# A change to a kernel

A Trainium2 kernel in raw Bass. Each change is traced through the code before it is run; then its result is given, and at the end why.

## The inputs

From the reference program:

~~~python
D_MODEL = 1024
BATCH = 1
SEQ = 1024
DEPTH = 1
HEAD_DIM = 64
A_GROUPS = ((128, 1), (512, 4), (2048, 16))
A_HEADS = 4
A_QKV_COLS = len(A_GROUPS) * 3 * A_HEADS * HEAD_DIM
A_OUT = A_HEADS * HEAD_DIM
B_Q_HEADS = 8
B_KV_HEADS = 2
B_GROUP = B_Q_HEADS // B_KV_HEADS
B_WINDOW = 128
B_Q_COLS = B_Q_HEADS * HEAD_DIM
B_KV_COLS = B_KV_HEADS * HEAD_DIM
M_HEADS = 4
M_HEAD_DIM = 128
M_Q_COLS = M_HEADS * M_HEAD_DIM
MEM_LEN = 256
IN_SPLITS = (A_QKV_COLS,
             A_QKV_COLS + B_Q_COLS,
             A_QKV_COLS + B_Q_COLS + B_KV_COLS,
             A_QKV_COLS + B_Q_COLS + 2 * B_KV_COLS)
IN_COLS = IN_SPLITS[-1] + M_Q_COLS
N_BRANCH = 3
D_FF = 2816
CONV_WIDTH = 3
ROPE_THETA = 500000.0
ROPE_DIM_FRAC = 4
BLOCK = 128
EPS = 1e-6
kernel_name = 'hybrid_dilated_swa_memory_convffn'
_drawn_inputs = setup_inputs
def setup_inputs(seed: int = 0) -> dict:
    key = jax.random.key(seed)
    ks = jax.random.split(key, 32)
    f32 = jnp.float32
    L = DEPTH
    def w(k, shape, fan_in):
        return jax.random.normal(k, shape, f32) * (fan_in ** -0.5)
    def gain(k, shape):
        return 1.0 + 0.02 * jax.random.normal(k, shape, f32)
    positions = (jax.random.randint(ks[2], (BATCH, 1), 0, 1024, dtype=jnp.int32)
                 + jnp.arange(SEQ, dtype=jnp.int32)[None, :])
    return {
        'x': jax.random.normal(ks[0], (BATCH, SEQ, D_MODEL), f32),
        'mem': jax.random.normal(ks[1], (BATCH, MEM_LEN, D_MODEL), f32),
        'positions': positions,
        'attn_norm': gain(ks[3], (L, D_MODEL)),
        'w_in': w(ks[4], (L, D_MODEL, IN_COLS), D_MODEL),
        'a_q_norm': gain(ks[5], (L, len(A_GROUPS), HEAD_DIM)),
        'a_k_norm': gain(ks[6], (L, len(A_GROUPS), HEAD_DIM)),
        'b_q_norm': gain(ks[7], (L, HEAD_DIM)),
        'b_k_norm': gain(ks[8], (L, HEAD_DIM)),
        'b_sinks': jax.random.normal(ks[9], (L, B_Q_HEADS), f32),
        'mem_norm': gain(ks[10], (L, D_MODEL)),
        'w_mem_kv': w(ks[11], (L, D_MODEL, 2 * M_Q_COLS), D_MODEL),
        'm_q_norm': gain(ks[12], (L, M_HEAD_DIM)),
        'm_k_norm': gain(ks[13], (L, M_HEAD_DIM)),
        'w_o_a': w(ks[14], (L, A_OUT, D_MODEL), A_OUT),
        'w_o_b': w(ks[15], (L, B_Q_COLS, D_MODEL), B_Q_COLS),
        'w_o_m': w(ks[16], (L, M_Q_COLS, D_MODEL), M_Q_COLS),
        'w_gate': w(ks[17], (L, D_MODEL, N_BRANCH * D_MODEL), D_MODEL),
        'b_gate': 0.01 * jax.random.normal(ks[18], (L, N_BRANCH * D_MODEL), f32),
        'w_out': w(ks[19], (L, D_MODEL, D_MODEL), D_MODEL),
        'ffn_norm': gain(ks[20], (L, D_MODEL)),
        'w_up': w(ks[21], (L, D_MODEL, 2 * D_FF), D_MODEL),
        'conv_w': w(ks[22], (L, CONV_WIDTH, 2 * D_FF), CONV_WIDTH),
        'conv_b': 0.01 * jax.random.normal(ks[23], (L, 2 * D_FF), f32),
        'w_down': w(ks[24], (L, D_FF, D_MODEL), D_FF),
    }
def setup_inputs(seed=0):
    import zlib
    import numpy as np
    out = dict(_drawn_inputs(seed))
    spreads = {}
    factors = {'attn_norm': 8.0,
     'a_q_norm': 8.0,
     'a_k_norm': 8.0,
     'b_q_norm': 8.0,
     'b_k_norm': 8.0,
     'b_sinks': 55.203,
     'mem_norm': 8.0,
     'm_q_norm': 8.0,
     'm_k_norm': 8.0,
     'b_gate': 33.767,
     'ffn_norm': 10.677,
     'conv_b': 20.917}
    for name, (base, spread) in spreads.items():
        noise = np.random.default_rng([zlib.crc32(name.encode()), seed]).standard_normal(out[name].shape)
        drawn = base * np.exp(spread * noise) if base else spread * noise
        out[name] = jnp.asarray(drawn.astype(out[name].dtype))
    for name, factor in factors.items():
        out[name] = (out[name] * factor).astype(out[name].dtype)
    return out
~~~

## The kernel

This version passes the check below. Parts that the changes do not touch are left out, as marked.

~~~python
import math
from collections import namedtuple
from contextlib import ExitStack
import concourse.bass as bass
import numpy as np
from concourse import mybir
F32 = mybir.dt.float32
F32R = mybir.dt.float32r
I32 = mybir.dt.int32
ALU = mybir.AluOpType
ACT = mybir.ActivationFunctionType
AX = mybir.AxisListType
# ... lines 13 to 18 left out
HALF = ROT // 2
# ... lines 20 to 91 left out
def layer(nc, x, mem, positions, attn_norm, w_in, a_q_norm, a_k_norm, b_q_norm, b_k_norm, b_sinks,
          mem_norm, w_mem_kv, m_q_norm, m_k_norm, w_o_a, w_o_b, w_o_m, w_gate, b_gate, w_out,
          ffn_norm, w_up, conv_w, conv_b, w_down, out):
    S, D = x.shape[1], x.shape[2]
    NT, NK = S // P, D // P
# ... lines 97 to 102 left out
    with ExitStack() as whole:
# ... lines 104 to 125 left out
        x1, spare = attn_out[:, 0:NT, :], attn_out[:, NT:NT + 2, :]
# ... lines 127 to 131 left out
        with ExitStack() as middle:
            taps = sb("taps", [P, 4, 2 * FF // P], ctx=middle)
            bias = sb("gate_bias", [P, 3 * NK], ctx=middle)
            x1_stats = sb("x1_stats", [P, NK + 2 * NT], ctx=middle)
            f_in = [sem(f"f_in{b}") for b in range(4)]
            out_done, x1_done, m_lo, h_lo, h_last, taps_ready = (
                sem(n) for n in ("out_done", "x1_done", "m_lo", "h_lo", "h_last", "taps_ready"))
# ... lines 139 to 157 left out
            ffn = feed_forward(nc, sem, w_up, w_down, out_t, ps, act_hi, act_lo, attn_out, attn_lo, staging, taps, ffn_area,
                               late_slot, f_hi, f_lo, t_all, f_in, out_done, x1_done, m_lo, h_lo, h_last, taps_ready)
            gates_and_outputs(nc, x_t, w_gate, b_gate, w_o_a, w_o_b, w_o_m, w_out, ffn_norm, conv_w, conv_b, w_up, ps,
                              act_hi, act_lo, ident, half_power, attn_out, attn_hi, attn_lo, first_gate, first_gate_in,
                              g_raw, g_hi, g_lo, gate, bias, gates_dram, o_raw, o_hi, o_lo, merged, wo_raw, wo,
                              x1, x1_stats, spare, ffn_area, taps, f_in, out_done, x1_done, m_lo, h_lo, h_last, taps_ready, ffn)
# ... lines 164 to 174 left out
def input_projections(nc, x_t, mem_t, positions, attn_norm, w_in, a_q_norm, a_k_norm, b_q_norm, b_k_norm,
                      b_sinks, mem_norm, w_mem_kv, m_q_norm, m_k_norm, w_gate, w_raw, first_gate, first_gate_in, stats_dram, factor_dram, ps, act_hi, act_lo,
                      ident, ident_ready, half_power, attn_out, gathered_odd):
    NK, S = act_hi.shape[1], act_hi.shape[2]
    NX = 10
    inv_d = 1.0 / (NK * P)
    with ExitStack() as ctx:
# ... lines 182 to 266 left out
        def x_split(eng, n):
            eng.wait_ge(x_lo_even, (n + 1) // 2)
            eng.wait_ge(x_lo_odd, n // 2)
# ... lines 270 to 274 left out
        def x_low(eng, n):
            eng.wait_ge(x_hi, n + 1)
            hi, lo, c = (mem_hi, mem_lo, n) if n < 2 else (act_hi, act_lo, n - 2)
            eng.tensor_tensor(lo[:, :, c * P:(c + 1) * P], x_slot[n].rearrange("p (k n) -> p k n", n=P),
                              hi[:, :, c * P:(c + 1) * P].bitcast(F32), ALU.subtract
                              ).then_inc(x_lo_odd if n % 2 else x_lo_even, 1)
        def w_split(eng, n):
            on_pool, on_dve = low_count(n)
            eng.wait_ge(w_lo_pool, on_pool)
            if on_dve:
                eng.wait_ge(w_lo_dve, on_dve)
        def w_low(eng, n):
            na, nb = STAGES[n // 8][4:6]
            eng.wait_ge(w_hi_done, n + 1)
            eng.tensor_tensor(w_lo[:, n % 8, 0:na + nb], raw(n)[:, 0:na + nb],
                              w_hi[:, n % 8, 0:na + nb].bitcast(F32), ALU.subtract
# ... lines 291 to 298 left out
        def gather_from(eng, j):
            if not strided(j - 1):
                eng.wait_ge(x_hi, NX)
                x_split(eng, NX)
            eng.wait_ge(proj_done, j - 1)
        def v_wait(eng, j):
            before = units_before(j - RK + 2)
            if before:
                eng.wait_ge(pv_done, before)
# ... lines 308 to 397 left out
        def _(pool):
# ... lines 399 to 414 left out
            def x_rms(n):
                pool.wait_ge(x_sq, n + 1)
                link(pool.tensor_scalar(row_rstd[:, n:n + 1], row_sums[:, n:n + 1], inv_d, EPS, ALU.mult, ALU.add))
# ... lines 418 to 422 left out
            def norm_and_rope(j):
# ... lines 424 to 430 left out
                link(pool.tensor_scalar(head_rstd[:, i % 2, 0:nh], head_ss[:, i % 2, 0:nh], 1.0 / dh, EPS,
                                        ALU.mult, ALU.add))
# ... lines 433 to 457 left out
                pool.tensor_tensor(buf[:, :, 0:ROT], rope_a[:, 0:nh, :], rope_b[:, 0:nh, :],
                                   ALU.add).then_inc(roped, 1)
# ... lines 460 to 609 left out
        def _(dve):
# ... lines 611 to 625 left out
            def angles():
# ... lines 627 to 629 left out
                link(dve.tensor_reduce(parity[:, 1:2], prob[:, 1, 1, 0:64], AX.X, ALU.add))
                link(dve.tensor_scalar(parity[:, 0:1], parity[:, 1:2], -1.0, MASKED, ALU.mult, ALU.add))
# ... lines 632 to 645 left out
            def reduce_angles():
# ... lines 647 to 651 left out
                link(dve.tensor_scalar(turns[:, 0, :], angle[:, 0, :], 1.0 / two_pi, 0.25, ALU.mult, ALU.add))
                link(dve.tensor_scalar(turns[:, 0, :], turns[:, 0, :], magic, None, ALU.add))
                link(dve.tensor_scalar(turns[:, 1, :], angle[:, 1, :], 1.0 / two_pi, magic, ALU.mult, ALU.add))
                link(dve.tensor_scalar(turns[:, :, :], turns[:, :, :], -magic, None, ALU.add))
                for part in (part1, part2, part3):
                    link(dve.scalar_tensor_tensor(out=angle[:, :, :], in0=turns[:, :, :], scalar=-part, in1=angle[:, :, :],
                                                  op0=ALU.mult, op1=ALU.add))
                link(dve.tensor_scalar(angle[:, 0, :], angle[:, 0, :], math.pi / 2, None, ALU.add))
# ... lines 660 to 671 left out
            def sum_squares(j):
# ... lines 673 to 680 left out
                dve.tensor_reduce(head_ss[:, i % 2, 0:nh], square[:, 0:nh * dh].rearrange("p (h d) -> p h d", d=dh),
                                  AX.X, ALU.add).then_inc(ss_done, 1)
# ... lines 683 to 726 left out
            def minima(n):
# ... lines 728 to 739 left out
                for e in range(2):
                    low, _ = unit_stats(n, e)
                    start = START_MIN if kind == "A" else neg_sink[:, u + 4 * e:u + 4 * e + 1]
                    ins = dve.tensor_tensor_reduce(prob[:, n % RP, e, c0:256].rearrange("p (b n) -> p b n", n=P),
                                                   scores[:, e, c0:256].rearrange("p (b n) -> p b n", n=P), mask, 1.0, start,
                                                   ALU.add, ALU.min, low)
# ... lines 746 to 748 left out
                if kind == "B":
                    dve.wait_ge(min_done, n + 1)
                    dve.tensor_tensor(small[:, n % RP, 4:6], small[:, n % RP, 0:2], neg_sink[:, u:u + 5:4],
                                      ALU.subtract).then_inc(sink_gap, 1)
            def divide(n):
# ... lines 754 to 759 left out
                if kind == "B":
                    dve.wait_ge(sink_exp, count_b(n) + 1)
                    link(dve.tensor_tensor(small[:, n % RP, 6:8], total, small[:, n % RP, 4:6], ALU.add))
# ... lines 763 to 783 left out
            def merge_factors():
# ... lines 785 to 794 left out
                for g in range(3):
                    ins = dve.tensor_tensor(e[:, g], mx, lows[g], ALU.subtract)
# ... lines 797 to 802 left out
                link(dve.tensor_tensor(total, f[:, 0], f[:, 1], ALU.add))
                link(dve.tensor_tensor(total, total, f[:, 2], ALU.add))
# ... lines 805 to 810 left out
            def merge_use(m):
# ... lines 812 to 828 left out
                dve.tensor_tensor(dst, dst, src, ALU.add).then_inc(group_added, 1)
# ... lines 830 to 1047 left out
def gates_and_outputs(nc, x_t, w_gate, b_gate, w_o_a, w_o_b, w_o_m, w_out, ffn_norm, conv_w, conv_b, w_up, ps,
                      act_hi, act_lo, ident, half_power, attn_out, attn_hi, attn_lo, first_gate, first_gate_in,
                      g_raw, g_hi, g_lo, gate, bias, gates_dram, o_raw, o_hi, o_lo, merged, wo_raw, wo,
                      x1, x1_stats, spare, staged, taps, f_in, out_done, x1_done, m_lo, h_lo, h_last, taps_ready, ffn):
    NT, NK, D = x1.shape[1], act_hi.shape[1], x1.shape[2]
    NG, UN, NS = BR * NK, 2 * BR, 2 * NK
# ... lines 1054 to 1057 left out
    HALF = [slice(0, 512), slice(512, 1024)]
    with ExitStack() as ctx:
        def sem(name):
            return ctx.enter_context(nc.semaphore(name))
        gain, sums, rstd = x1_stats[:, 0:NK], x1_stats[:, NK:NK + NT], x1_stats[:, NK + NT:NK + 2 * NT]
# ... lines 1063 to 1071 left out
        res_in = [sem(f"res_in{t}") for t in range(NT // 2)]
# ... lines 1073 to 1076 left out
        SUMS = [(t, 0) for t in range(4)] + [(t, 1) for t in range(4)] + [(t, h) for t in range(4, NT) for h in range(2)]
# ... lines 1078 to 1081 left out
        def wait_g_low(eng, n):
            if n == 0:
                eng.wait_ge(g_lo_first, 1)
            else:
                eng.wait_ge(g_lo_done, n)
        def wo_free(eng, n):
            eng.wait_ge(out_summed, UN * (NK - 1) + (2 if n < 2 else 4 if n < 6 else UN))
            if n >= 10:
                eng.wait_ge(added, 4 * NK)
            if WO_SLOT[n] == 0:
                eng.wait_ge(m_lo, NK)
        block = ctx.enter_context(nc.Block())
        @block.sync
        def _(sp):
# ... lines 1096 to 1144 left out
            for n in range(NS):
# ... lines 1146 to 1148 left out
                if 6 <= n < 6 + NT:
# ... lines 1150 to 1159 left out
            for t in range(NT):
# ... lines 1161 to 1164 left out
        def _(act):
# ... lines 1166 to 1221 left out
            for t in range(NT):
# ... lines 1223 to 1232 left out
            act.wait_ge(x1_turned, NT)
            act.activation(taps[:].rearrange("p j n -> p (j n)"), ps[:, 0, 0:4 * TAPS], ACT.Copy).then_inc(taps_ready, 1)
            high(NT - 1)
            ffn.scalar(act)
        @block.gpsimd
        def _(pool):
            def low_o_weights(f, b):
                i0, tiles = O_TILES[b]
                pool.wait_ge(o_hi_done, BR * f + b + 1)
                pool.tensor_tensor(o_lo[:, i0:i0 + tiles, :], o_raw[:, i0:i0 + tiles, :],
                                   o_hi[:, i0:i0 + tiles, :].bitcast(F32), ALU.subtract).then_inc(o_lo_done, 1)
            def low_merged(f):
                pool.wait_ge(m_hi, f + 1)
                pool.tensor_tensor(act_lo[:, f, :], merged[:, f, :], act_hi[:, f, :].bitcast(F32), ALU.subtract).then_inc(m_lo, 1)
            def low_w_out(n):
                pool.wait_ge(wo_hi_done, n + 1)
                pool.tensor_tensor(wo[:, WO_SLOT[n], 1, :], wo_raw[:, n % NRAW_O, :],
                                   wo[:, WO_SLOT[n], 0, :].bitcast(F32), ALU.subtract).then_inc(wo_lo_done, 1)
            for n in range(1, NG):
                pool.wait_ge(g_hi_done, n + 1)
                pool.tensor_tensor(g_lo[:, n % 3], g_raw[:, n % 2], g_hi[:, n % 3].bitcast(F32), ALU.subtract).then_inc(g_lo_done, 1)
# ... lines 1254 to 1266 left out
            def low(t):
                pool.wait_ge(h_hi, t + 1)
                pool.tensor_tensor(act_lo[:, :, t * P:(t + 1) * P], staged[:, t % 2, :].rearrange("p (k n) -> p k n", n=P),
                                   act_hi[:, :, t * P:(t + 1) * P].bitcast(F32), ALU.subtract).then_inc(h_lo, 1)
            for t in range(NT):
                pool.wait_ge(x1_sq, t + 1)
                pool.tensor_scalar(rstd[:, t:t + 1], sums[:, t:t + 1], 1.0 / D, EPS, ALU.mult, ALU.add).then_inc(x1_rs, 1)
# ... lines 1274 to 1281 left out
        def _(dve):
            dve.wait_ge(g_hi_done, 1)
            dve.tensor_tensor(g_lo[:, 0], first_gate, g_hi[:, 0].bitcast(F32), ALU.subtract).then_inc(g_lo_first, 1)
            for i in range(AT):
                dve.wait_ge(attn_hi_done, i + 1)
                dve.tensor_tensor(attn_lo[:, i, :], attn_out[:, i, :], attn_hi[:, i, :].bitcast(F32), ALU.subtract
                                  ).then_inc(attn_lo_done, 1)
            def weigh(f, b, half):
                at = UN * f + 2 * b + half
                if half == 0:
                    dve.wait_ge(gate_in[b], 16 * (f + 1))
                dve.wait_ge(out_summed, at + 1)
                dst = merged[:, f, HALF[half]] if b == 0 else gate[:, b, HALF[half]]
                dve.tensor_tensor(dst, ps[:, 4 + at % 4, :], gate[:, b, HALF[half]], ALU.mult).then_inc(weighed, 1)
            def add(f, b, half):
# ... lines 1297 to 1300 left out
                dve.tensor_tensor(dst, dst, gate[:, b, HALF[half]], ALU.add).then_inc(added, 1)
            for f in range(NK):
                for b in range(BR):
                    for half in range(2):
                        weigh(f, b, half)
                        if b >= 1 and half == 1:
                            add(f, b, 0)
                            add(f, b, 1)
            def gained(t):
                dve.wait_ge(x1_turned, t + 1 + (t == NT - 1))
# ... lines 1311 to 1314 left out
            for n, (t, half) in enumerate(SUMS):
                if half == 0:
                    dve.wait_ge(res_in[t // 2], 32)
                dve.wait_ge(out_done, n + 1)
                dst = x1[:, t, half * 512:(half + 1) * 512]
                dve.tensor_tensor(dst, ps[:, n % 4, :], dst, ALU.add).then_inc(x1_done, 1)
# ... lines 1321 to 1326 left out
            gained(NT - 1)
            t = NT - 1
            dve.wait_ge(h_hi, t + 1)
            dve.tensor_tensor(act_lo[:, :, t * P:(t + 1) * P], staged[:, t % 2, :].rearrange("p (k n) -> p k n", n=P),
                              act_hi[:, :, t * P:(t + 1) * P].bitcast(F32), ALU.subtract).then_inc(h_last, 1)
            ffn.vector(dve)
        @block.tensor
        def _(pe):
# ... lines 1335 to 1346 left out
            for f in range(NK):
                for b in range(BR):
# ... lines 1349 to 1351 left out
                    for half in range(2):
                        at = UN * f + 2 * b + half
                        if at >= 4:
                            pe.wait_ge(weighed, at - 3)
                        for i in range(tiles):
                            for m, (w, a) in enumerate(((o_hi, attn_hi), (o_hi, attn_lo), (o_lo, attn_hi))):
                                ins = pe.matmul(ps[:, 4 + at % 4, :], w[:, i0 + i, :], a[:, t0 + i, HALF[half]],
# ... lines 1359 to 1367 left out
            def share(n, k):
# ... lines 1369 to 1373 left out
                if k == NK - 1:
                    ins.then_inc(out_done, 1)
# ... lines 1376 to 1381 left out
            for n in range(4, 2 * NT):
# ... lines 1383 to 1393 left out
            pe.wait_ge(x1_done, 2 * NT - 3)
# ... lines 1395 to 1398 left out
            turn(NT - 1)
            ffn.tensor(pe)
FeedForward = namedtuple("FeedForward", "store_x1 first_high first_low sync scalar gpsimd vector tensor_first tensor")
def feed_forward(nc, sem, w_up, w_down, out_t, ps, act_hi, act_lo, attn_out, attn_lo, staging, taps, ffn_area, late_slot,
                 f_hi, f_lo, t_all, f_in, out_done, x1_done, m_lo, h_lo, h_last, taps_ready):
    NK, S, NT = act_hi.shape[1], act_hi.shape[2], 8
    FT = w_down.shape[1] // P
    H = S // 2
    HALF = [slice(0, H), slice(H, S)]
    z_dram = nc.dram_tensor("z", (FT, P, S), F32, kind="Internal").ap()
    x1_dram = nc.dram_tensor("x1_kept", (NT, P, S), F32, kind="Internal").ap()
    w_hi_done, w_lo_done, s_added, p_done = (sem(n) for n in ("fw_hi_done", "fw_lo_done", "s_added", "p_done"))
# ... lines 1411 to 1417 left out
    sums_raw = ffn_area[:, 6:8, :].rearrange("p a (b n) -> p (a b) n", b=2)
    z_raw = sums_raw
    s1, u2, u3 = (staging[:, i * H:(i + 1) * H] for i in range(3))
    conv = attn_out[:, NT:NT + 2, :]
# ... lines 1422 to 1427 left out
    PLAIN = 2
    GROUPS = [[(0, 0), (1, 0), (0, 1), (1, 1)], [(0, 0), (0, 1), (1, 0), (1, 1)]]
    GROUP_BANK = [[1, 2, 3, 0], [4, 5, 6, 7]]
    A11, A12, A22, S1, S2, S3, S4 = range(7)
    P1, P6, P5, P2, P7, P4, P3 = range(7)
    def done(p, i):
        return 4 * p + i + 1 if p < PLAIN else 4 * PLAIN + 7 * (p - PLAIN) + i + 1
    CAST_ORDER = {0: ("tile0", "tile1"), 1: ("A1", "A22", "A21"), 2: ("S2", "S34", "A1", "S1", "A22")}
    LATER = ("S12", "A1", "A22", "S34")
    def cast_count(p, part):
        if p < 3:
            return sum(len(CAST_ORDER[m]) for m in range(p)) + CAST_ORDER[p].index(part) + 1
        return sum(len(CAST_ORDER[m]) for m in range(3)) + 4 * (p - 3) + LATER.index(part) + 1
    def raw_tile(p, e):
        return ffn_area[:, 2 + 2 * (p % 2) + e, :]
    def wait_raw(eng, p, e):
        eng.wait_ge(f_in[2 * (p % 2) + e], 16 * (p // 2 + 1))
    def copied_count(p):
        return 4 * PLAIN + p - PLAIN + 1
    U2, C11, U3, U4, C22, C21, C12 = range(1, 8)
    LAST_READ = {P6: U2, P5: C22, P2: C11, P7: U3, P4: C21, P3: C12}
    def summed_count(p, which):
        return 7 * (p - PLAIN) + which
    def bank_of(p, i):
        return (7 * (p - PLAIN) + i) % 8
    def bank(p, i):
        return ps[:, bank_of(p, i), :]
    def bank_read(eng, p, i):
        if i == P1:
            eng.wait_ge(copied, copied_count(p))
        else:
            eng.wait_ge(summed, summed_count(p, LAST_READ[i]))
    PARTS = {"tile0": (0, 0, S), "tile1": (1, 0, S), "A1": (0, 0, S), "A21": (1, 0, H), "A22": (1, H, S)}
    PLACE = {"A1": (A11, A12), "A22": (A22, A22), "A21": (S1, S1), "S1": (S1, S1), "S2": (S2, S2), "S12": (S1, S2),
             "S34": (S3, S4)}
    def part_source(p, part):
        if part in PARTS:
            e, lo, hi = PARTS[part]
            return raw_tile(p, e)[:, lo:hi]
        a, b = PLACE[part]
        return sums_raw[:, a - S1:b - S1 + 1, :].rearrange("p a n -> p (a n)")
    def part_place(p, part, parts, first):
        if p == 0:
            return first[:, PARTS[part][0], :]
        a, b = PLACE[part]
        return parts[:, a:b + 1, :].rearrange("p a n -> p (a n)")
    def wd_slot(k):
        if k < 3:
            return attn_lo[:, 2 * k, :], attn_lo[:, 2 * k + 1, :]
        if k < 9:
            j, m = (k - 3) // 2, (k - 3) % 2
            return tuple(t_all[:, j, w, 2 * m:2 * m + 2, :].rearrange("p a n -> p (a n)") for w in range(2))
        if k < 17:
            return act_hi[:, k - 9, :], act_lo[:, k - 9, :]
        if k < 20:
            i = 2 * (k - 17)
            return tuple(f[:, i:i + 2, :].rearrange("p a n -> p (a n)") for f in (f_hi, f_lo))
        if k == 20:
            return late_slot[:, 0, :], late_slot[:, 1, :]
        return attn_lo[:, 8, :], attn_lo[:, 9, :]
    def wd_free(eng, k):
        if k < 3:
            eng.wait_ge(t_lo_done, 8)
        elif k < 9:
            eng.wait_ge(p_done, done(FT - 1, P7))
        elif k < 20:
            eng.wait_ge(p_done, done(FT - 1, P3))
        elif k == 20:
            eng.wait_ge(tapped, 4 * FT)
        else:
            eng.wait_ge(z_out, 16 * FT)
    def wd_raw(k):
        return ffn_area[:, 2 + k % 4, :]
    WD_LOADS = [6, 6, 5, 5]
    def z_place_free(eng, m):
        if m >= 2:
            h, k = (m - 2) // FT, (m - 2) % FT
            if k < FT - 2:
                eng.wait_ge(k_done, (FT - 2) * h + k + 1)
            else:
                eng.wait_ge(y_done, 8 * (h + 1))
    def kept(t):
        return ffn_area[:, 2 + t, :]
    BANK = [(bank_of(FT - 1, 0) - 1 + i) % 8 for i in range(8)]
    def store_x1(sp, t):
        sp.dma_start(x1_dram[t], attn_out[:, t, :]).then_inc(x1_out, 16)
    def sync(sp):
        def load_up(p):
            last = {0: "tile1", 1: "A21"}
            sp.wait_ge(w_lo_done, cast_count(p - 2, last.get(p - 2, "A22")))
            for e in range(2):
                load_w_up(sp, w_up, ffn_area, p, e, f_in)
        def store_z(p):
            sp.wait_ge(z_done, p + 1)
            sp.dma_start(z_dram[p], conv[:, 0, :]).then_inc(z_out, 16)
        def load_wd(k):
            if k < 4:
                sp.wait_ge(w_lo_done, cast_count(FT - 2 + k // 2, "A22"))
            else:
                sp.wait_ge(wd_lo_done, k - 3)
            sp.dma_start(wd_raw(k), w_down[0, k * P:(k + 1) * P, :]).then_inc(f_in[k % 4], 16)
        def load_z(m):
            h, k = m // FT, m % FT
            sp.wait_ge(z_out, 16 * (k + 1))
            if m < 4:
                sp.wait_ge(w_lo_done, cast_count(FT - 1, "S34"))
            else:
                sp.wait_ge(z_lo_done, m - 3)
            sp.dma_start(z_raw[:, m % 4, :], z_dram[k, :, HALF[h]]).then_inc(z_in[m % 4], 16)
        def load_kept(h, t):
            if h == 0:
                sp.wait_ge(wd_lo_done, 4 * (WD_LOADS[t] - 1) + t + 1)
            else:
                sp.wait_ge(stored, 16 * 8)
            sp.dma_start(kept(t), x1_dram[4 * h + t]).then_inc(f_in[t], 16)
        def store_out(h, i):
            t, half = i // 2, i % 2
            sp.wait_ge(y_added, 8 * h + i + 1)
            sp.dma_start(out_t[4 * h + t][:, HALF[half]], kept(t)[:, HALF[half]]).then_inc(stored, 16)
        load_up(2)
        load_up(3)
        store_z(0)
        sp.wait_ge(x1_out, 16 * NT)
        for p in range(4, FT):
            load_up(p)
            store_z(p - 3)
        store_z(FT - 3)
        for k in range(2):
            load_wd(k)
        for m in range(2):
            load_z(m)
        for k in range(2, 4):
            load_wd(k)
        store_z(FT - 2)
        for m in range(2, 4):
            load_z(m)
        store_z(FT - 1)
        for k in range(4, FT):
            load_wd(k)
            load_z(k)
        for t in (2, 3, 0, 1):
            load_kept(0, t)
        for m in range(FT, FT + 4):
            load_z(m)
        for i in range(8):
            store_out(0, i)
        for m in range(FT + 4, 2 * FT):
            load_z(m)
            if m == FT + 8:
                for t in range(4):
                    load_kept(1, t)
        for i in range(8):
            store_out(1, i)
        sp.wait_ge(stored, 16 * 16)
    def high(act, p, part):
        act.activation(part_place(p, part, f_hi, first_hi), part_source(p, part), ACT.Copy).then_inc(w_hi_done, 1)
    def first_high(act, e):
        wait_raw(act, 0, e)
        high(act, 0, ("tile0", "tile1")[e])
    def scalar(act):
        def copy_group(p, g):
            e, half = GROUPS[p][g]
            act.wait_ge(p_done, done(p, g))
            if p == 0:
                if e == 0:
                    act.wait_ge(h_lo, NT - 1)
                else:
                    act.wait_ge(h_last, 1)
            else:
                act.wait_ge(tapped, 4 * (p - 1) + (2 if e else 4))
            act.activation(u[:, e, HALF[half]], ps[:, GROUP_BANK[p][g], :], ACT.Copy).then_inc(copied, 1)
        def t_high(j, r):
            act.wait_ge(t_made, 10 * r + (4, 8, 6, 10)[j])
            if j == 2:
                act.wait_ge(p_done, done(0, 3))
            if j == 3:
                act.wait_ge(p_done, done(1, 3))
                dst, src = act_hi[:, 2 * r:2 * r + 2, HALF[1]], t4_raw[:, r]
            else:
                dst, src = t_all[:, j, 0, 2 * r:2 * r + 2, :], (t1_raw, t2_raw, t3_raw)[j]
            act.activation(dst, src, ACT.Copy).then_inc(t_hi_done, 1)
        def cast(p, part):
            if part in PARTS:
                wait_raw(act, p, PARTS[part][0])
            else:
                act.wait_ge(s_added, 4 * (p - PLAIN) + (1 if part == "S1" else 3 if part in ("S2", "S12") else 4))
            if p == 1:
                act.wait_ge(out_done, 2 * NT)
            elif p == 2:
                if part in ("A1", "S1", "A22"):
                    act.wait_ge(p_done, done(1, 1 if part == "A1" else 3))
            else:
                act.wait_ge(p_done, done(p - 1, {"S12": P5, "A1": P2, "A22": P4, "S34": P3}[part]))
            high(act, p, part)
        def first_copy(p):
            act.wait_ge(p_done, done(p, P1))
            if p > PLAIN:
                act.wait_ge(summed, summed_count(p - 1, C11))
            act.activation(s1, bank(p, P1), ACT.Copy).then_inc(copied, 1)
        def own_tap(p, e):
            feature = p + e * FT
            if p < PLAIN:
                act.wait_ge(copied, 4 * p + 4)
            elif e == 1:
                act.wait_ge(summed, summed_count(p, C21))
            else:
                act.wait_ge(summed, summed_count(p, C12))
            if p >= 1:
                if e == 1:
                    act.wait_ge(z_done, p)
                else:
                    act.wait_ge(z_out, 16 * p)
            act.activation(conv[:, e, :], u[:, e, :], ACT.Identity, scale=taps[:, 2, feature:feature + 1],
                           bias=taps[:, 3, feature:feature + 1]).then_inc(tap2_done, 1)
        def silu(p):
            act.wait_ge(tapped, 4 * p + 4)
            act.activation(conv[:, 0, :], conv[:, 0, :], ACT.Silu).then_inc(silu_done, 1)
        def z_high(m):
            act.wait_ge(z_in[m % 4], 16 * (m // 4 + 1))
            z_place_free(act, m)
            if m < 2:
                act.wait_ge(t_lo_done, 8)
            act.activation(z_hi[:, m % 2, :], z_raw[:, m % 4, :], ACT.Copy).then_inc(z_hi_done, 1)
        def wd_high(k):
            act.wait_ge(f_in[k % 4], 16 * (FT // 2 + k // 4 + 1))
            wd_free(act, k)
            act.activation(wd_slot(k)[0], wd_raw(k), ACT.Copy).then_inc(wd_hi_done, 1)
        act.wait_ge(taps_ready, 1)
        copy_group(0, 0)
        for part in CAST_ORDER[1]:
            cast(1, part)
        copy_group(0, 1)
        t_high(0, 0)
        copy_group(0, 2)
        t_high(1, 0)
        copy_group(0, 3)
        t_high(2, 0)
        cast(2, "S2")
        cast(2, "S34")
        own_tap(0, 1)
        own_tap(0, 0)
        t_high(0, 1)
        t_high(2, 1)
        t_high(1, 1)
        cast(2, "A1")
        silu(0)
        for g in range(4):
            copy_group(1, g)
        cast(2, "S1")
        cast(2, "A22")
        for r in range(2):
            t_high(3, r)
        for p in range(PLAIN, FT):
            if p >= 3:
                cast(p, "S34")
            own_tap(p - 1, 1)
            first_copy(p)
            own_tap(p - 1, 0)
            if p + 1 < FT:
                cast(p + 1, "S12")
            silu(p - 1)
            if p + 1 < FT:
                cast(p + 1, "A1")
                cast(p + 1, "A22")
        for k in range(2):
            wd_high(k)
        z_high(0)
        wd_high(2)
        z_high(1)
        own_tap(FT - 1, 1)
        own_tap(FT - 1, 0)
        silu(FT - 1)
        for k in range(3, FT):
            wd_high(k)
            z_high(k - 1)
        for m in range(FT - 1, 2 * FT):
            z_high(m)
    def low(pool, p, part):
        pool.wait_ge(w_hi_done, cast_count(p, part))
        pool.tensor_tensor(part_place(p, part, f_lo, first_lo), part_source(p, part),
# ... lines 1708 to 1713 stand in the diff
            pool.wait_ge(t_hi_done, n)
            if j == 3:
                dst, hi, src = (a[:, 2 * r:2 * r + 2, HALF[1]] for a in (act_lo, act_hi)), None, t4_raw[:, r]
                dst, hi = dst
            else:
# ... lines 1719 to 1739 stand in the diff
                               ).then_inc(z_lo_done, 1)
# ... lines 1741 to 1747 stand in the diff
        low(pool, 2, "S34")
        t_low(0, 1)
        t_low(2, 1)
        t_low(1, 1)
        for part in ("A1", "S1", "A22"):
            low(pool, 2, part)
        t_low(3, 0)
        t_low(3, 1)
        for p in range(PLAIN, FT):
# ... lines 1757 to 1763 stand in the diff
            z_low(m)
    def vector(dve):
        def combine(r):
            a, b = slice(2 * r, 2 * r + 2), slice(4 + 2 * r, 6 + 2 * r)
            hi, lo = act_hi[:].bitcast(F32), act_lo[:].bitcast(F32)
            at = 10 * r
            def step(n, out, x, y, op):
                ins = dve.tensor_tensor(out, x, y, op)
                ins.then_inc(t_made, 1)
            if r == 1:
                dve.wait_ge(t_lo_done, 1)
            step(1, t1_raw, hi[:, a, HALF[1]], hi[:, a, HALF[0]], ALU.subtract)
            step(2, low_raw, lo[:, a, HALF[1]], lo[:, a, HALF[0]], ALU.subtract)
            if r == 1:
                dve.wait_ge(t_lo_done, 3)
            step(3, t3_raw, hi[:, b, HALF[1]], hi[:, a, HALF[1]], ALU.subtract)
            dve.wait_ge(t_made, at + 2)
            step(4, t1_raw, t1_raw, low_raw, ALU.add)
            step(5, t2_raw, lo[:, b, HALF[1]], lo[:, a, HALF[1]], ALU.subtract)
            dve.wait_ge(t_made, at + 5)
            step(6, t3_raw, t3_raw, t2_raw, ALU.add)
            dve.wait_ge(t_made, at + 6)
            step(7, t2_raw, t3_raw, hi[:, a, HALF[0]], ALU.add)
            dve.wait_ge(t_made, at + 7)
            step(8, t2_raw, t2_raw, lo[:, a, HALF[0]], ALU.add)
            dve.wait_ge(t_made, at + 8)
            step(9, t4_raw[:, r], t2_raw, hi[:, b, HALF[0]], ALU.subtract)
            dve.wait_ge(t_made, at + 9)
            step(10, t4_raw[:, r], t4_raw[:, r], lo[:, b, HALF[0]], ALU.subtract)
        def other_taps(p, e):
            dst, src, feature = conv[:, e, :], u[:, e, :], p + e * FT
            at = 4 * p + (0 if e else 2)
            dve.wait_ge(tap2_done, 2 * p + (1 if e else 2))
            dve.scalar_tensor_tensor(out=dst[:, 1:S], in0=src[:, 0:S - 1], scalar=taps[:, 1, feature:feature + 1],
                                     in1=dst[:, 1:S], op0=ALU.mult, op1=ALU.add).then_inc(tapped, 1)
            dve.wait_ge(tapped, at + 1)
            dve.scalar_tensor_tensor(out=dst[:, 2:S], in0=src[:, 0:S - 2], scalar=taps[:, 0, feature:feature + 1],
                                     in1=dst[:, 2:S], op0=ALU.mult, op1=ALU.add).then_inc(tapped, 1)
        def product(p):
            dve.wait_ge(silu_done, p + 1)
            dve.wait_ge(tapped, 4 * p + 2)
            dve.tensor_tensor(conv[:, 0, :], conv[:, 0, :], conv[:, 1, :], ALU.mult).then_inc(z_done, 1)
        def u2_sum(p):
            dve.wait_ge(copied, copied_count(p))
            dve.wait_ge(p_done, done(p, P6))
            dve.tensor_tensor(u2, bank(p, P6), s1, ALU.add).then_inc(summed, 1)
        def c11_sum(p):
            dve.wait_ge(p_done, done(p, P2))
            dve.tensor_tensor(u[:, 0, HALF[0]], bank(p, P2), s1, ALU.add).then_inc(summed, 1)
        def u3_u4_sums(p):
            dve.wait_ge(p_done, done(p, P7))
            dve.wait_ge(summed, summed_count(p, U2))
            dve.tensor_tensor(u3, bank(p, P7), u2, ALU.add).then_inc(summed, 1)
            dve.wait_ge(summed, summed_count(p, U3))
            dve.tensor_tensor(u2, bank(p, P5), u2, ALU.add).then_inc(summed, 1)
        def c22_sum(p):
            dve.tensor_tensor(u[:, 1, HALF[1]], bank(p, P5), u3, ALU.add).then_inc(summed, 1)
        def c21_sum(p):
            dve.wait_ge(p_done, done(p, P4))
            dve.tensor_tensor(u[:, 1, HALF[0]], u3, bank(p, P4), ALU.subtract).then_inc(summed, 1)
        def c12_sum(p):
            dve.wait_ge(p_done, done(p, P3))
            dve.wait_ge(summed, summed_count(p, U4))
            dve.tensor_tensor(u[:, 0, HALF[1]], bank(p, P3), u2, ALU.add).then_inc(summed, 1)
        def wd_low(k):
            hi, lo = wd_slot(k)
            dve.wait_ge(wd_hi_done, k + 1)
            dve.tensor_tensor(lo, wd_raw(k), hi.bitcast(F32), ALU.subtract).then_inc(wd_lo_done, 1)
        def add(h, i):
            t, half = i // 2, i % 2
            if half == 0:
                dve.wait_ge(f_in[t], 16 * (FT // 2 + WD_LOADS[t] + h + 1))
            dve.wait_ge(y_done, 8 * h + i + 1)
            dst = kept(t)[:, HALF[half]]
            dve.tensor_tensor(dst, ps[:, BANK[i], :], dst, ALU.add).then_inc(y_added, 1)
        dve.wait_ge(taps_ready, 1)
        dve.wait_ge(h_lo, NT - 1)
        dve.wait_ge(h_last, 1)
        dve.wait_ge(x1_out, 16 * NT)
        for r in range(2):
            combine(r)
        for e in (1, 0):
            other_taps(0, e)
        product(0)
        for p in range(PLAIN, FT):
            if p > PLAIN:
                c12_sum(p - 1)
            other_taps(p - 1, 1)
# ... lines 1852 to 1857 stand in the diff
            c21_sum(p)
        for k in range(3):
            wd_low(k)
        c12_sum(FT - 1)
        for e in (1, 0):
            other_taps(FT - 1, e)
        product(FT - 1)
        for k in range(3, FT):
            wd_low(k)
        for h in range(2):
            for i in range(8):
                add(h, i)
    def block_product(pe, out, w_at, acts, start=True, stop=True):
        for k in range(4):
            a_hi, a_lo = acts(k)
            w_hi, w_lo = w_at(k)
            for i, (w, a) in enumerate(((w_hi, a_hi), (w_hi, a_lo), (w_lo, a_hi))):
                ins = pe.matmul(out, w, a, start=(start and k == 0 and i == 0), stop=(stop and k == 3 and i == 2))
        return ins
    def act_at(depth, half):
        return lambda k: (act_hi[:, 4 * depth + k, HALF[half]], act_lo[:, 4 * depth + k, HALF[half]])
    def t_at(j):
        if j == 3:
            return act_at(0, 1)
        return lambda k: (t_all[:, j, 0, k, :], t_all[:, j, 1, k, :])
    def slot_at(slot):
        return lambda k: (f_hi[:, slot, k * P:(k + 1) * P], f_lo[:, slot, k * P:(k + 1) * P])
    def first_at(e, depth):
        cols = [slice((4 * depth + k) * P, (4 * depth + k + 1) * P) for k in range(4)]
        return lambda k: (first_hi[:, e, cols[k]], first_lo[:, e, cols[k]])
    def group(pe, p, g):
        e, half = GROUPS[p][g]
        if p == 0:
            pe.wait_ge(w_lo_done, cast_count(0, ("tile0", "tile1")[e]))
        else:
            pe.wait_ge(w_lo_done, cast_count(1, ("A1", "A21")[e]))
        out = ps[:, GROUP_BANK[p][g], :]
        for depth in range(2):
            w_at = first_at(e, depth) if p == 0 else slot_at(((A11, A12), (S1, A22))[e][depth])
            ins = block_product(pe, out, w_at, act_at(depth, half), depth == 0, depth == 1)
        ins.then_inc(p_done, 1)
    def tensor_first(pe):
        pe.wait_ge(h_lo, 4)
        pe.wait_ge(x1_done, 14)
        group(pe, 0, 0)
    def tensor(pe):
        pe.wait_ge(x1_done, 15)
        group(pe, 0, 1)
        pe.wait_ge(h_lo, NT - 1)
        pe.wait_ge(h_last, 1)
        pe.wait_ge(x1_done, 16)
        group(pe, 0, 2)
        pe.wait_ge(taps_ready, 1)
        group(pe, 0, 3)
        for g in range(4):
            group(pe, 1, g)
        def weights_ready(p, part):
            pe.wait_ge(w_lo_done, cast_count(p, part))
        def bank_ready(p, i):
            if p == PLAIN:
                pe.wait_ge(copied, 4 if bank_of(p, i) < 4 else 4 + bank_of(p, i) - 3)
            elif i > P1:
                bank_read(pe, p - 1, i - 1)
            elif p == PLAIN + 1:
                pe.wait_ge(copied, 4 * PLAIN)
            else:
                bank_read(pe, p - 2, P3)
        def product(p, i, slot, acts):
            bank_ready(p, i)
            block_product(pe, bank(p, i), slot_at(slot), acts).then_inc(p_done, 1)
        for p in range(PLAIN, FT):
            later = p > PLAIN
            weights_ready(p, "A1")
            product(p, P1, A11, act_at(0, 0))
            weights_ready(p, "S12" if later else "S2")
            if not later:
                pe.wait_ge(t_lo_done, 6)
            product(p, P6, S2, t_at(1))
            if not later:
                weights_ready(p, "S1")
            product(p, P5, S1, t_at(0))
            product(p, P2, A12, act_at(1, 0))
            weights_ready(p, "S34")
# ... lines 1941 to 2001 left out
~~~

## The check

Each version is built for the chip and then run in the instruction-level simulator with its race detector on. The run must end, and the outputs must be finite and agree with the reference within bounds. A version can fail by a data race, a semaphore race, a deadlock, NaN or inf, wrong values, a read of memory that it has not written, or a refusal by the build. The simulator fills memory that was never written with NaN and refuses most reads of bytes that still belong to an earlier tile. The race detector takes semaphore waits and drains, with what follows from them, as order. Queue order serves between TensorE's matmuls and transposes, except in the row-tile case below; on another engine it does not order a compute instruction's write after an earlier compute instruction's read, whatever the distance. It also counts as data races, when nothing orders them, two engines on one PSUM bank and 32-partition quadrant, reads included; two matmuls from different row tiles of one tiling mode into one bank and quadrant; and two Pool instructions in which different Q7 cores both read or both write the same 16 partitions, the cores being counted from each operand's start partition. A wait on an engine's compute instruction covers its earlier compute instructions. Most reads of SBUF or PSUM bytes last written under another tensor's name are refused, padding included.

## Change 1, to the kernel above

~~~diff
--- before.py
+++ after.py
@@ -1708,6 +1708,21 @@
                            part_place(p, part, f_hi, first_hi).bitcast(F32), ALU.subtract).then_inc(w_lo_done, 1)
     def first_low(pool, e):
         low(pool, 0, ("tile0", "tile1")[e])
+    def add_weights(eng, p):
+        for e in range(2):
+            wait_raw(eng, p, e)
+        if p == PLAIN:
+            eng.wait_ge(out_done, 2 * NT)
+        else:
+            eng.wait_ge(w_lo_done, cast_count(p - 1, "S34" if p - 1 > PLAIN else "S1"))
+        a1, a2 = raw_tile(p, 0), raw_tile(p, 1)
+        at = 4 * (p - PLAIN)
+        eng.tensor_tensor(sums_raw[:, 0, :], a2[:, HALF[0]], a2[:, HALF[1]], ALU.add).then_inc(s_added, 1)
+        eng.tensor_tensor(sums_raw[:, 2, :], a1[:, HALF[0]], a2[:, HALF[0]], ALU.subtract).then_inc(s_added, 1)
+        eng.wait_ge(s_added, at + 1)
+        eng.tensor_tensor(sums_raw[:, 1, :], sums_raw[:, 0, :], a1[:, HALF[0]], ALU.subtract).then_inc(s_added, 1)
+        eng.wait_ge(s_added, at + 3)
+        eng.tensor_tensor(sums_raw[:, 3, :], a1[:, HALF[1]], sums_raw[:, 1, :], ALU.subtract).then_inc(s_added, 1)
     def gpsimd(pool):
         def t_low(j, r):
             n = {(0, 0): 1, (1, 0): 2, (2, 0): 3, (0, 1): 4, (2, 1): 5, (1, 1): 6, (3, 0): 7, (3, 1): 8}[j, r]
@@ -1719,21 +1734,6 @@
                 dst, hi = (t_all[:, j, w, 2 * r:2 * r + 2, :] for w in (1, 0))
                 src = (t1_raw, t2_raw, t3_raw)[j]
             pool.tensor_tensor(dst, src, hi.bitcast(F32), ALU.subtract).then_inc(t_lo_done, 1)
-        def add_weights(p):
-            for e in range(2):
-                wait_raw(pool, p, e)
-            if p == PLAIN:
-                pool.wait_ge(out_done, 2 * NT)
-            else:
-                pool.wait_ge(w_lo_done, cast_count(p - 1, "S34" if p - 1 > PLAIN else "S1"))
-            a1, a2 = raw_tile(p, 0), raw_tile(p, 1)
-            at = 4 * (p - PLAIN)
-            pool.tensor_tensor(sums_raw[:, 0, :], a2[:, HALF[0]], a2[:, HALF[1]], ALU.add).then_inc(s_added, 1)
-            pool.tensor_tensor(sums_raw[:, 2, :], a1[:, HALF[0]], a2[:, HALF[0]], ALU.subtract).then_inc(s_added, 1)
-            pool.wait_ge(s_added, at + 1)
-            pool.tensor_tensor(sums_raw[:, 1, :], sums_raw[:, 0, :], a1[:, HALF[0]], ALU.subtract).then_inc(s_added, 1)
-            pool.wait_ge(s_added, at + 3)
-            pool.tensor_tensor(sums_raw[:, 3, :], a1[:, HALF[1]], sums_raw[:, 1, :], ALU.subtract).then_inc(s_added, 1)
         def z_low(m):
             pool.wait_ge(z_hi_done, m + 1)
             pool.tensor_tensor(z_lo[:, m % 2, :], z_raw[:, m % 4, :], z_hi[:, m % 2, :].bitcast(F32), ALU.subtract
@@ -1741,7 +1741,7 @@
         for part in CAST_ORDER[1]:
             low(pool, 1, part)
         t_low(0, 0)
-        add_weights(2)
+        add_weights(pool, 2)
         t_low(1, 0)
         t_low(2, 0)
         low(pool, 2, "S2")
@@ -1757,7 +1757,6 @@
             if p >= 3:
                 low(pool, p, "S34")
             if p + 1 < FT:
-                add_weights(p + 1)
                 for part in ("S12", "A1", "A22"):
                     low(pool, p + 1, part)
         for m in range(2 * FT):
@@ -1852,6 +1851,8 @@
             u2_sum(p)
             other_taps(p - 1, 0)
             product(p - 1)
+            if p + 1 < FT:
+                add_weights(dve, p + 1)
             c11_sum(p)
             u3_u4_sums(p)
             c22_sum(p)
~~~

### Trace

1. The diff, in order.
 - Hunk 1 adds `add_weights(eng, p)` at the level of `feed_forward`. It waits on `f_in`, then `out_done` or `w_lo_done`, reads `raw_tile(p, 0..1)`, writes `sums_raw[:, 0..3, :]` and increments `s_added` four times.
 - Hunk 2 removes the same body from `gpsimd`, where the engine was fixed as `pool`.
 - Hunk 3 passes `pool` for p = 2.
 - Hunk 4 drops `add_weights(p + 1)` from the Pool loop over p.
 - Hunk 5 adds `add_weights(dve, p + 1)` to the Vector loop, after `product(p - 1)` and before `c11_sum(p)`.

2. Hunks 1 and 2, names. `wait_raw`, `cast_count`, `raw_tile`, `sums_raw`, `HALF` and `s_added` are all defined in `feed_forward`, so the moved function resolves them. Both engines call it after its definition. The body matches the old one line for line with `eng` for `pool`. The names close.

3. Hunk 5, operand legality. `sums_raw` is a view of `ffn_area[:, 6:8, :]`, and the raw tiles are `ffn_area[:, 2..5, :]`. All are F32 in SBUF with 512 columns per half, and both inputs come from one tensor at the same start partition. VectorE takes two SBUF inputs, and the quadrants agree. The sums contain no new bytes, only another writer. Nothing here is refused.

4. Hunk 3, the first trip. For p = 2 Pool still waits for `out_done` at 2 * NT = 16 and raises `s_added` from 0 to 4. ACT's `cast(2, "S2")` waits for 3 and `cast(2, "S34")` for 4. These are served by Pool as before.

5. Do two engines incrementing `s_added` make a semaphore race at the handover? Vector's `add_weights(dve, 3)` waits for `w_lo_done` at `cast_count(2, "S1")` = 2 + 3 + 3 + 1 = 9. Pool's `low(pool, 2, "S34")` stands before `low(pool, 2, "S1")`, and its high part was cast only after `s_added` reached 4. Thus Pool's four increments precede Vector's fifth. No later trip uses Pool for the sums, so the handover closes.

6. Are the buffers free for Vector? The wait for 9 covers Pool's lows of "S2", "S34", "A1" and "S1" of p = 2, and each low follows its ACT cast through `w_hi_done`. The rows of `sums_raw` are therefore past their readers. For p = 4 the wait is `cast_count(3, "S34")` = 10 + 4 = 14, the last part of p = 3, which covers all readers of the p = 3 sums. The raw tiles of Vector's sums are protected the other way: from p = 5 on, `load_up(p)` waits for the low of "A22" of p - 2. Pool reaches that low only after its low of "S12" for the same p, and the "S12" cast waits for the third sum. The fourth sum reads `a1` and is not covered by that third increment, but `cast(p, "S12")` needs 3 and nothing printed for "A22" needs 4. What orders the fourth sum before a reload of `a1`? Before the change Pool ran the sums itself ahead of its lows; now the order would have to come another way. Whether any trip gets that far depends on progress, which is traced next.

7. Hunk 5, what the new consumer order demands. For the trip p = 2, Vector runs, as printed: `other_taps(1, 1)`, `u2_sum(2)`, `other_taps(1, 0)`, `product(1)`, `add_weights(dve, 3)`, `c11_sum(2)`. The relevant lines are:
 - `product`: `dve.wait_ge(silu_done, p + 1)`, which for p = 1 is `silu_done` at 2.
 - `add_weights(dve, 3)`: at = 4, raising `s_added` from 4 to 8, only after `product(1)` in the queue.

8. Who raises `silu_done` to 2? ACT's prologue has `silu(0)`, giving 1. The second is `silu(1)`, in ACT's loop at p = 2. That loop reads: `own_tap(1, 1)`, `first_copy(2)`, `own_tap(1, 0)`, then `if p + 1 < FT: cast(p + 1, "S12")`, then `silu(p - 1)`. FT is 2816 / 128 = 22, so the cast is issued at p = 2.

9. What does `cast(3, "S12")` wait for? "S12" is not in `PARTS`, so the line is `act.wait_ge(s_added, 4 * (p - PLAIN) + (... 3 if part in ("S2", "S12") ...))` = 4 * 1 + 3 = 7. `s_added` stands at 4 after Pool's only call. Increments 5, 6 and 7 come only from `add_weights(dve, 3)`.

10. Can anything break the circle? ACT is held at `s_added` >= 7 before `silu(1)`. Vector is held at `silu_done` >= 2 in `product(1)` before its sums. The Trainium skill states that the ScalarE and VectorE queues are strict FIFO, so neither can pass the held instruction. No other printed line increments `silu_done`. Pool's loop, with its call removed, next needs `low(pool, 3, "S12")`, which waits for ACT's cast of that part. Before the change Pool's own call supplied 5 to 8 without waiting for `product(1)`; that supply is gone.

11. Do the engines reach this point? `own_tap(1, 1)` needs `copied` at 8 and `z_done` at 1, both from earlier work. `first_copy(2)` needs P1 of p = 2, whose weights are "A1" of p = 2 and whose bank gate is an earlier `copied`. `own_tap(1, 0)` needs `z_out` at 16, from `store_z(0)`. `store_z(0)` stands after `load_up(3)`, which needs `w_lo_done` for "A21" of p = 1, already met. Vector's `u2_sum(2)` needs P6 of p = 2, served by "S2" and `t_lo_done` 6. All are supplied, so both engines arrive and stop.

12. Weighing. The handover in step 5 closes on the wait for 9. The fourth-sum question in step 6 concerns a later trip that is never executed. The cycle of steps 7 to 10 is certain on every schedule at p = 2: Vector waits for `silu(1)`, and ACT waits for the sums queued behind that product. The forecast is a run that stops without finishing.

Verdict before the run: it deadlocks (chance of passing: 2 in 100).

### Result

The version deadlocked.

~~~text
DeadlockException: Deadlock detected!
simulate(): machine quiescent with 17 timeline(s) still parked — deadlock:
  core 0 I-10550: parked on SemWait { wait: SyncWait { sync_type: semaphore, id: 182, ant_name: Some("fw_hi_done"), wait_mode: sem_ge_imm, wait_value: Some(11), wait_reg: None }, receive_overhead_ns: 35 }
  core 0 I-11149: parked on SemWait { wait: SyncWait { sync_type: semaphore, id: 190, ant_name: Some("silu_done"), wait_mode: sem_ge_imm, wait_value: Some(2), wait_reg: None }, receive_overhead_ns: 11 }
  core 0 I-14526: parked on SemWait { wait: SyncWait { sync_type: semaphore, id: 183, ant_name: Some("fw_lo_done"), wait_mode: sem_ge_imm, wait_value: Some(12), wait_reg: None }, receive_overhead_ns: 12 }
[cut]
~~~

## Trying a fix

Steps 7 to 10 of the trace found the circle between Vector and ACT. In the message, `silu_done` at 2 is Vector's wait in `product(1)`, `fw_hi_done` at 11 is Pool's `low(3, "S12")`, and `fw_lo_done` at 12 is TensorE's wait for "A1" of p = 3. The message is cut after these three.

~~~diff
--- before.py
+++ after.py
@@ -1851,7 +1851,7 @@
             u2_sum(p)
             other_taps(p - 1, 0)
-            product(p - 1)
             if p + 1 < FT:
                 add_weights(dve, p + 1)
+            product(p - 1)
             c11_sum(p)
             u3_u4_sums(p)
~~~

The sums of p + 1 now precede the product that waits for `silu(p - 1)`; their own wait, the lows up to "S34" of p (9 for the first), needs nothing behind them. Step 6's fourth sum closes too: `load_up(p + 2)` follows `store_z(p - 2)` in Sync's queue, whose `z_done` wait counts `product(p - 2)`, now behind `add_weights(dve, p)`. The last tiles' `load_wd` follow `store_z(FT - 3)`. Left-out lines remain a small risk. Chance of passing: 90 in 100.

The patched version passed the check.

The run confirms that the circle is gone and that no race is reported; the patched version was not run on a chip. The patch cures the fault and keeps the sums on Vector, but `product(p - 1)` now waits behind them. Hoisting `silu(p - 1)` in ACT's loop would also break the circle, but leave step 6's reload unordered. In the forecast, "up to "S34" of p (9 for the first)" is inexact: 9 is `cast_count(2, "S1")`.

## Why change 1 failed

The deciding rule is that a wait at the head of an in-order queue holds everything behind it, so the work behind it must not supply that wait. It comes from the code's waits, and the Trainium skill's page "TensorE: Matmul & The Clock Gate" states that the ScalarE and VectorE queues are strict FIFO. In the kernel before the change, Pool made these sums without waiting for `product(1)`. A chip would hang too, by the same circle.

The trace in hindsight. The forecast of a deadlock was right, and steps 7 to 10 decided it. Step 6 left open what orders the fourth sum's read of `a1` before the reload. The first run does not settle it, since it stops first. By the printed waits the concern holds for the changed order: `load_up(5)` follows `store_z(1)`, which waits for `product(1)`, and that product stood ahead of `add_weights(dve, 3)`. In the patched version the product stands behind those sums, so the same wait orders the reload after them.

To carry over. When work moves to another engine's in-order queue, check every wait queued ahead of it against the consumers of its results. Also check which buffer reloads relied on the old engine's order.
